# A change to a kernel

A Trainium2 kernel in Tile for eight cores. Each change is traced through the code before it is run; then its result is given, and at the end why.

## The inputs

From the reference program:

~~~python
D_MODEL = 1024
BATCH = 1
SEQ = 512
DEPTH = 1
GRID_W = 64
HEAD_DIM = 64
ATTN_HEADS = 8
ATTN_KV_HEADS = 2
ATTN_GROUP = ATTN_HEADS // ATTN_KV_HEADS
ROPE_THETA = 10000.0
Q_BLOCK = 128
HGRN_HEADS = 8
HGRN_KEY_DIM = 64
HGRN_VAL_DIM = 64
HGRN_CHUNK = 32
ATTN_WIDTH = ATTN_HEADS * HEAD_DIM
KV_WIDTH = ATTN_KV_HEADS * HEAD_DIM
HGRN_KW = HGRN_HEADS * HGRN_KEY_DIM
HGRN_VW = HGRN_HEADS * HGRN_VAL_DIM
D_FF = 2816
NORM_EPS = 1e-6
IN_SPLITS = (ATTN_WIDTH, KV_WIDTH, KV_WIDTH, HGRN_KW, HGRN_KW, HGRN_KW, HGRN_VW, HGRN_VW, D_MODEL, D_MODEL)
IN_WIDTH = 3 * KV_WIDTH + ATTN_WIDTH - KV_WIDTH + 3 * HGRN_KW + 2 * HGRN_VW + 2 * D_MODEL
kernel_name = "hybrid_gqa_axial_hgrn2_macaron"
_drawn_inputs = setup_float32
def setup_float32(seed: int = 0) -> dict:
    key = jax.random.key(0)
    ks = jax.random.split(key, 20)
    f32 = jnp.float32
    def w(k, shape, fan_in):
        return jax.random.normal(k, shape, f32) * (fan_in ** -0.5)
    def gain(k, shape):
        return 1.0 + 0.02 * jax.random.normal(k, shape, f32)
    return {
        "x": jax.random.normal(ks[0], (BATCH, SEQ, D_MODEL), f32),
        "ffn1_norm_g": gain(ks[1], (DEPTH, D_MODEL)),
        "ffn1_w_gate": w(ks[2], (DEPTH, D_MODEL, D_FF), D_MODEL),
        "ffn1_w_up": w(ks[3], (DEPTH, D_MODEL, D_FF), D_MODEL),
        "ffn1_w_down": w(ks[4], (DEPTH, D_FF, D_MODEL), D_FF),
        "mix_norm_g": gain(ks[5], (DEPTH, D_MODEL)),
        "w_in": w(ks[6], (DEPTH, D_MODEL, IN_WIDTH), D_MODEL),
        "q_norm_g": gain(ks[7], (DEPTH, HEAD_DIM)),
        "k_norm_g": gain(ks[8], (DEPTH, HEAD_DIM)),
        "hgrn_lb_logits": 0.1 * jax.random.normal(ks[9], (2, DEPTH + 1, HGRN_KW), f32),
        "hgrn_out_norm_g": gain(ks[10], (DEPTH, HGRN_VW)),
        "w_branch_attn": w(ks[11], (DEPTH, ATTN_WIDTH, D_MODEL), ATTN_WIDTH),
        "w_branch_hgrn": w(ks[12], (DEPTH, HGRN_VW, D_MODEL), HGRN_VW),
        "w_out": w(ks[13], (DEPTH, D_MODEL, D_MODEL), D_MODEL),
        "ffn2_norm_g": gain(ks[14], (DEPTH, D_MODEL)),
        "ffn2_w_gate": w(ks[15], (DEPTH, D_MODEL, D_FF), D_MODEL),
        "ffn2_w_up": w(ks[16], (DEPTH, D_MODEL, D_FF), D_MODEL),
        "ffn2_w_down": w(ks[17], (DEPTH, D_FF, D_MODEL), D_FF),
        "final_norm_g": gain(ks[18], (D_MODEL,)),
    }
def setup_float32(seed=0):
    import zlib
    import numpy as np
    out = dict(_drawn_inputs(seed))
    spreads = {}
    factors = {'ffn1_norm_g': 5.869,
     'mix_norm_g': 5.759,
     'q_norm_g': 8.0,
     'k_norm_g': 8.0,
     'hgrn_lb_logits': 8.0,
     'hgrn_out_norm_g': 8.0,
     'ffn2_norm_g': 7.548,
     'final_norm_g': 2.91}
    for name, (base, spread) in spreads.items():
        noise = np.random.default_rng([zlib.crc32(name.encode()), seed]).standard_normal(out[name].shape)
        drawn = base * np.exp(spread * noise) if base else spread * noise
        out[name] = __import__('jax').numpy.asarray(drawn.astype(out[name].dtype))
    for name, factor in factors.items():
        out[name] = (out[name] * factor).astype(out[name].dtype)
    return out
def setup_inputs():
    return {k: jnp.asarray(v).astype(jnp.bfloat16) for k, v in setup_float32(0).items()}
~~~

## The kernel

This version passes the check below. Parts that the changes do not touch are left out, as marked.

~~~python
import numpy as np
import ml_dtypes
import concourse.bass as bass
from concourse import mybir
from concourse.libnrt import PhysicalAddress, logical_to_physical_core_id, get_dma_mask_from_physical
BF = mybir.dt.bfloat16
F16 = mybir.dt.float16
F32 = mybir.dt.float32
AF = mybir.ActivationFunctionType
OP = mybir.AluOpType
AX = mybir.AxisListType
EPS = 1e-6
def input_shard_spec():
    w4 = ("core_b", "hbm")
    return {
        "x": (None, "core_a", None),
        "ffn1_w_gate": (None, None, w4), "ffn1_w_up": (None, None, w4), "ffn1_w_down": (None, w4, None),
        "ffn2_w_gate": (None, None, w4), "ffn2_w_up": (None, None, w4), "ffn2_w_down": (None, w4, None),
        "w_branch_attn": (None, None, "hbm"), "w_branch_hgrn": (None, None, "hbm"),
        "w_out": (None, "hbm", None),
        "hgrn_lb_logits": (None, None, "hbm"), "hgrn_out_norm_g": (None, "hbm"),
    }
# ... lines 23 to 27 left out
def count(arm, lg):
    base = arm.logical - arm.logical % 8
    ph = logical_to_physical_core_id(base + lg, arm.node_id_4)
    return bin(get_dma_mask_from_physical(ph, arm.pa.phys)).count("1")
# ... lines 32 to 45 left out
    mask = np.zeros((128, 2, 128), ml_dtypes.bfloat16)
# ... lines 47 to 54 left out
def kernel(tc, ins, outs):
    nc = tc.nc
    V, A, T, G, SP = nc.vector, nc.scalar, nc.tensor, nc.gpsimd, nc.sync
# ... lines 58 to 63 left out
    d_pair = nc.inline_tensor((np.tile(eye[:64, :64], (2, 2))).astype(np.float32), name="c_pair")
    d_rope = nc.inline_tensor(rope_consts(), name="c_rope")
    SYNC = mybir.DependencyInfo(mybir.DependencyClass.Sync, mybir.DependencyReason.DATA)
    with tc.sbuf_pool(name="w", bufs=1) as wp, tc.psum_pool(name="ps", bufs=5) as pp:
        def sb(shape, dt, name, tag=None):
            return wp.tile(shape, dt, name=name, tag=tag or name)
        def bank(name, dt=F32, hold=False):
            return pp.tile([128, 512] if dt == F32 else [128, 1024], dt, name=name, tag="hold" if hold else "bank", bufs=3 if hold else 5)
        gates = {}
        def load(out, in_, gate=None):
            d = SP.dma_start(out=out, in_=in_)
            if gate is not None:
                gates.setdefault(gate, []).append(d)
            return d
        def mark(gate, inst):
            for d in gates.pop(gate, ()):
                tc.add_manual_dep(d.ins, inst.ins.name, SYNC, reason="load window " + gate)
# ... lines 81 to 84 left out
        ident = sb([128, 128], BF, "ident")
        gain_r = sb([24, 128], BF, "gain_r")
        xin = sb([128, 2, 1024], BF, "xin", tag="b4")
# ... lines 88 to 94 left out
        A.dma_start(out=ident[:], in_=d_id[:, :])
# ... lines 96 to 135 left out
        msk = sb([128, 2, 128], BF, "msk")
# ... lines 137 to 142 left out
        wba = sb([128, 4, 512], BF, "wba")
        wbh = sb([128, 4, 512], BF, "wbh")
# ... lines 145 to 147 left out
        hng = sb([128, 256], BF, "hng")
# ... lines 149 to 166 left out
        for c in range(2):
            load(fng[64 * c:64 * c + 64, :], ins["final_norm_g"][512 * c:512 * c + 512].partition_broadcast(64), "g7")
        load(pairm[:], d_pair[:, :], "g7")
        r1 = sb([128, 3, 1024], BF, "r1")
        kv = sb([128, 4, 192], F16, "kv")
        rs = sb([128, 3, 2, 2, 66], BF, "rs")
        oa = sb([128, 4, 128], BF, "oa")
        oh = sb([128, 4, 128], BF, "oh")
        r2 = sb([128, 1024], BF, "r2")
        hxo = sb([128, 8, 128], BF, "hxo")
        ryo = sb([128, 8], F32, "ryo")
        x2r = sb([128, 512], BF, "x2r")
        r3 = sb([128, 4, 512], BF, "r3")
        outb = sb([128, 8, 512], BF, "outb")
        nhalf = sb([128, 8], F32, "nhalf")
        ones = sb([128, 128], F32, "ones")
        wu = sb([128, 512], BF, "wu", tag="ex")
        V.memset(wu[:], 0.0)
        G.memset(nhalf[:], -0.5)
        rc2 = sb([128, 3], F32, "rc2")
# ... lines 187 to 194 left out
        def rstd_of(ss, n, scale, name, eng=None):
            o = sb([128, n], F32, name)
            (eng or G).tensor_scalar(out=o[:], in0=ss, scalar1=scale, scalar2=EPS, op0=OP.mult, op1=OP.add)
            G.tensor_tensor(out=o[:], in0=o[:], in1=nhalf[:, 0:n], op=OP.pow)
            return o
        with tc.collective(replica_groups=[list(range(8))],
                           shared_outs=[r1[:], kv[:], rs[:], oa[:], oh[:], r2[:], hxo[:], ryo[:], x2r[:], r3[:], outb[:]], sems=19) as cc, \
                tc.manual_schedule(engines={mybir.EngineType.PE, mybir.EngineType.Activation, mybir.EngineType.DVE, mybir.EngineType.Pool}):
            sem = cc.sems
            POOL = [mybir.EngineType.Pool]
            LAG, NLOC = 3, 5
# ... lines 206 to 208 left out
            def switch(lag=LAG):
                idx = len(sent)
                sent.append({})
                lo, done[0] = done[0], max(done[0], idx - lag + 1)
                for arm in tc.SwitchCoreId(POOL, n=128):
                    key = (arm.logical, arm.pa.phys)
                    for i_ in range(lo, idx - lag + 1):
                        drain(arm, key, i_)
                    yield (arm, idx, key)
# ... lines 218 to 221 left out
            def send(ctx, lg, dst, src, s):
                arm, idx, key = ctx
                pa, mask = peer(arm, lg)
                cc.remote_dma(dst, src, remote_sem=s, pid=pa.pnc, routing_id=pa.rid, dma_engine_mask=mask, local_sem=local[idx % NLOC])
                n_, srcs = sent[idx].get(key, (0, []))
                sent[idx][key] = (n_ + bin(mask).count("1"), srcs + [src])
            def warm(n, name):
                b_ = bank(name, hold=True)
                for _ in range(n):
                    T.matmul(b_[:], lhsT=wu[:, 0:128], rhs=wu[:], start=True, stop=True)
            warm(9, "wua")
# ... lines 233 to 257 left out
            R = sb([128, 256], F32, "R")
# ... lines 259 to 298 left out
            p1 = sb([128, 2, 1024], BF, "p1", tag="a4")
            for j in range(2):
                for n in range(2):
                    bd = bank(f"bd{j}{n}", hold=True)
                    for m in range(6):
                        mw = 128 if m < 5 else 64
                        mm = T.matmul(bd[:], lhsT=hT[0:mw, m, 128 * j:128 * j + 128], rhs=d1[0:mw, m, 512 * n:512 * n + 512],
                                      start=(m == 0), stop=(m == 5))
                        if j == 1 and n == 0 and m == 0:
                            mark("g0", mm)
                    A.activation(p1[:, j, 512 * n:512 * n + 256], bd[:, 0:256], AF.Copy, scale=0.5)
                    V.tensor_scalar(out=p1[:, j, 512 * n + 256:512 * n + 512], in0=bd[:, 256:512], scalar1=0.5, scalar2=None, op0=OP.mult)
                    if j == 1:
                        for ctx in switch():
                            arm = ctx[0]
                            lg = arm.logical % 8
                            send(ctx, lg ^ 1, r1[:, 2, 512 * n:512 * n + 512], p1[:, 1, 512 * n:512 * n + 512], sem[1 + 11 * n])
                            cc.wait_inc(sem[1 + 11 * n], count(arm, lg ^ 1), acquire=[r1[:, 2, 512 * n:512 * n + 512]])
                if j == 0:
                    A.activation(lbt[:], lbd[:].rearrange("p a b -> p (a b)"), AF.Tanh, scale=0.5)
                    V.tensor_scalar(out=lbt[:], in0=lbt[:], scalar1=-0.25, scalar2=-0.25, op0=OP.mult, op1=OP.add)
                    for ctx in switch():
                        arm = ctx[0]
                        lg = arm.logical % 8
                        send(ctx, lg ^ 2, r1[:, lg & 1, :], p1[:, 0, :], sem[0])
                        send(ctx, lg ^ 3, r1[:, lg & 1, :], p1[:, 0, :], sem[0])
                        cc.wait_inc(sem[0], count(arm, lg ^ 2) + count(arm, lg ^ 3), acquire=[r1[:, 0:2, :]])
            def sum_exchange(srcs, gcol, name, gate=None, gate_at=0, halves=True):
                hx = sb([128, 8, 128], BF, name)
                bs = [bank(name + "a"), bank(name + "b")]
                bx = [bank(name + "c", hold=True), bank(name + "d", hold=True)]
                last = len(srcs) - 1
                for i, s_ in enumerate(srcs):
                    for q_ in range(2):
                        for k in range(4 * q_, 4 * q_ + 4):
                            mm = T.matmul(bs[q_][:, 128 * (k % 4):128 * (k % 4) + 128], lhsT=s_[:, 128 * k:128 * k + 128], rhs=ident[:],
                                          start=(i == 0 and k % 4 == 0), stop=(i == last), skip_group_check=True)
                            if gate and i == gate_at and k == 0:
                                mark(gate, mm)
                        if i == last and q_ == 0 and halves:
                            T.matmul(bx[0][:], lhsT=ident[:], rhs=s_[:, 0:512], start=False, stop=True, skip_group_check=True)
                    for q_ in range(2):
                        if not (i == last and q_ == 0 and halves):
                            T.matmul(bx[q_][:], lhsT=ident[:], rhs=s_[:, 512 * q_:512 * q_ + 512], start=(i == 0), stop=(i == last), skip_group_check=True)
                for q_ in range(2):
                    V.tensor_tensor(out=hx[:, 4 * q_:4 * q_ + 4, :], in0=bs[q_][:].rearrange("p (k t) -> p k t", k=4),
                                    in1=gains[:, gcol + 4 * q_:gcol + 4 * q_ + 4].unsqueeze(2).to_broadcast([128, 4, 128]), op=OP.mult)
                ss = sb([128, 2], F32, name + "ss")
                for q_ in range(2):
                    A.activation(junk[:, 512 * q_:512 * q_ + 512], bx[q_][:], AF.Square, accum_out=ss[:, q_:q_ + 1])
                rr_ = sb([128, 2], F32, name + "r")
                V.scalar_tensor_tensor(out=rr_[:], in0=ss[:, 0:1].to_broadcast([128, 2]), scalar=ss[:, 1:2], in1=rc2[:, 0:2], op0=OP.add, op1=OP.mult)
                V.tensor_tensor(out=rr_[:], in0=rr_[:], in1=re2[:, 0:2], op=OP.add)
                G.tensor_tensor(out=rr_[:], in0=rr_[:], in1=nhalf[:, 0:2], op=OP.pow)
                xb = sb([128, 1024], BF, name + "x", tag="j2" if name == "hx2" else name + "x")
                return hx, rr_, xb, bx
            hx1, rx2, x1, bx1 = sum_exchange([xin[:, 1, :], r1[:, 0, :], r1[:, 1, :], p1[:, 1, :], r1[:, 2, :]], 8, "hx1", "g1", 3)
            rx, rxh = rx2[:, 0:1], rx2[:, 1:2]
            def proj(o, w, b_, lo=0):
                for k in range(8):
                    mm = T.matmul(b_[:, lo:lo + w], lhsT=hx1[:, k, :], rhs=wslice(o, w)[:, k, :], start=(k == 0), stop=(k == 7))
                return mm
# ... lines 361 to 377 left out
            nrx = sb([128, 1], F32, "nrx")
# ... lines 379 to 386 left out
            ssq = sb([128, 4], F32, "ssq")
# ... lines 388 to 411 left out
            eQ = sb([128, 2, 2, 256], BF, "eQ")
# ... lines 413 to 418 left out
            sqq = sb([128, 4, 64], F32, "sqq", tag="sgx")
# ... lines 420 to 435 left out
            V.tensor_scalar(out=hi[:], in0=bhi[:, 0:256], scalar1=rx, scalar2=None, op0=OP.mult)
            rope(G, 2, 4, 1)
            G.tensor_tensor(out=qr[:], in0=ra[:, 2:6, :], in1=rb[:, 2:6, :], op=OP.add)
            k3 = sb([128, 512], BF, "k3", tag="kx")
            V.tensor_tensor(out=k3[:], in0=kb[:], in1=eT[:], op=OP.mult)
            def kmm(d, p):
                bk = bank(f"bk{d}{p}")
                mm = T.matmul(bk[:], lhsT=lf[:, 256 * d + 128 * p:256 * d + 128 * p + 128], rhs=hcs[:, d, 0:512], start=True, stop=True)
                A.activation(eK[:, d, p, :], bk[:], AF.Exp)
                return mm
# ... lines 446 to 481 left out
                T.transpose(pq[:, 128 * p:128 * p + 128], qr[:, 2 * p:2 * p + 2, :].rearrange("p a b -> p (a b)"), ident16[:])
            qT = sb([128, 2, 128], F16, "qT")
            V.tensor_copy(qT[:].rearrange("p a b -> p (a b)"), pq[:, 0:256])
            V.tensor_reduce(out=ssq[:], in_=sqq[:], axis=AX.X, op=OP.add)
            rq = rstd_of(ssq[:], 4, 1.0 / 64, "rq", V)
            mx = sb([128, 4], F32, "mx")
            nb = sb([128, 4], F32, "nb")
            sums = sb([128, 4], F32, "sums")
            rsum = sb([128, 4], F32, "rsum")
            qsc = sb([128, 4], F32, "qsc")
            P = sb([128, 4, 512], F16, "P", tag="a4")
            PT = sb([128, 4, 4, 128], F16, "PT", tag="b4")
            q12 = sb([128, 2, 2, 2, 128], BF, "q12", tag="q12x")
            kK = sb([128, 2, 2, 4, 128], BF, "kK", tag="g6")
            bg_ = bank("pg", hold=True)
            proj(1408, 256, bg_)
            def kq(d):
                for p in range(2):
                    V.tensor_tensor(out=kK[:, d, p], in0=eK[:, d, p, :].rearrange("q (n s) -> q n s", n=4),
                                    in1=qkT[:, 2 + 2 * d + p, :].unsqueeze(1).to_broadcast([128, 4, 128]), op=OP.mult)
                    G.tensor_tensor(out=q12[:, d, p], in0=eQ[:, d, p, :].rearrange("q (a t) -> q a t", a=2),
                                    in1=qkT[:, p, :].unsqueeze(1).to_broadcast([128, 2, 128]), op=OP.mult)
            V.tensor_scalar(out=qsc[:], in0=rq[:], scalar1=0.125, scalar2=None, op0=OP.mult)
            bsa = []
            def score(hd):
                e, p = hd % 2, hd // 2
                b_ = bank(f"sa{hd}")
                bsa.append(b_)
                T.matmul(b_[:], lhsT=qT[64 * e:64 * e + 64, p, :], rhs=kv[64 * e:64 * e + 64, :, 0:128], start=True, stop=True)
                V.tensor_reduce(out=mx[:, hd:hd + 1], in_=b_[:], axis=AX.X, op=OP.max)
                V.tensor_scalar(out=nb[:, hd:hd + 1], in0=mx[:, hd:hd + 1], scalar1=qsc[:, hd:hd + 1], scalar2=-1.0, op0=OP.mult, op1=OP.mult)
                A.activation(P[:, hd, :], b_[:], AF.Exp, scale=qsc[:, hd:hd + 1], bias=nb[:, hd:hd + 1], accum_out=sums[:, hd:hd + 1])
            kq(0)
            score(0)
            score(1)
            kq(1)
            bga = bank("pga", hold=True)
            proj(1664, 512, bga)
            score(2)
            score(3)
            sc = [bank("sce"), bank("sco")]
            for d in range(2):
                for p in range(2):
                    for n in range(4):
                        for e in range(2):
                            i = 2 * p + d
                            T.matmul(sc[e][:, 128 * i + 32 * n:128 * i + 32 * n + 32], lhsT=kK[64 * e:64 * e + 64, d, p, n, :],
                                     rhs=q12[64 * e:64 * e + 64, d, p, 0, 32 * n:32 * n + 32], start=True, stop=True)
            sT = sb([128, 2, 2, 2, 128], BF, "sT", tag="thx")
            def pt(pr):
                bt = bank(f"bt{pr}", F16)
                for i in range(8):
                    hd, j = 2 * pr + i // 4, i % 4
                    T.transpose(bt[:, 128 * i:128 * i + 128], P[:, hd, 128 * j:128 * j + 128], ident16[:])
                return bt
            bt0 = pt(0)
            A.activation(PT[:, 0:2].rearrange("q a b c -> q (a b c)"), bt0[:], AF.Copy)
            for e in range(2):
                V.scalar_tensor_tensor(out=sT[:, e].rearrange("q p d t -> q p (d t)"), in0=sc[e][:].rearrange("q (p x) -> q p x", p=2), scalar=1e30,
                                       in1=msk[:].rearrange("q d t -> q (d t)").unsqueeze(1).to_broadcast([128, 2, 256]), op0=OP.min, op1=OP.mult)
            st = sb([128, 2, 2, 64], F32, "st")
            S = sb([128, 2, 2, 64], BF, "S")
            def dec(i):
                return rs[:, i, :, :, 64:65].to_broadcast([128, 2, 2, 64])
            bt1 = pt(1)
            A.activation(PT[:, 2:3].rearrange("q a b c -> q (a b c)"), bt1[:, 0:512], AF.Copy)
            V.tensor_copy(PT[:, 3:4].rearrange("q a b c -> q (a b c)"), bt1[:, 512:1024])
            A.preload_act_table_set("silu_and_others")
            V.reciprocal(rsum[:], sums[:])
            V.tensor_tensor(out=st[:], in0=rs[:, 0, :, :, 0:64], in1=dec(1), op=OP.mult)
            V.tensor_tensor(out=st[:], in0=st[:], in1=rs[:, 1, :, :, 0:64], op=OP.add)
            bh = [bank("bhe"), bank("bho")]
            for e in range(2):
                for p in range(2):
                    hd = 2 * p + e
                    o_ = bh[e][:, 64 * p:64 * p + 64]
                    for d in range(2):
                        T.matmul(o_, lhsT=sT[:, e, p, d, :], rhs=hi[:, 64 * hd:64 * hd + 64], start=(d == 0 and p == 0), stop=False, skip_group_check=True)
            bo = bank("bo")
            for hd in range(4):
                for j in range(4):
                    T.matmul(bo[:, 64 * hd:64 * hd + 64], lhsT=PT[:, hd, j, :], rhs=kv[:, j, 128:192], start=(j == 0), stop=(j == 3))
            ob = sb([128, 4, 64], BF, "ob")
            V.tensor_tensor(out=st[:], in0=st[:], in1=dec(2), op=OP.mult)
            V.tensor_tensor(out=S[:], in0=st[:], in1=rs[:, 2, :, :, 0:64], op=OP.add)
            V.tensor_tensor(out=ob[:], in0=bo[:, 0:256].rearrange("q (a b) -> q a b", a=4), in1=rsum[:].unsqueeze(2).to_broadcast([128, 4, 64]), op=OP.mult)
            sgn = sb([128, 256], F32, "sgn", tag="sgx")
            A.activation(sgn[:], bg_[:, 0:256], AF.Silu, scale=rx)
            tga = sb([128, 512], BF, "tga")
            A.activation(tga[:], bga[:], AF.Tanh, scale=rxh)
            for p in range(2):
                for e in range(2):
                    for d in range(2):
                        mm = T.matmul(bh[e][:, 64 * p:64 * p + 64], lhsT=q12[64 * e:64 * e + 64, d, p, 1, :], rhs=S[64 * e:64 * e + 64, d, p, :],
                                      start=False, stop=(d == 1), skip_group_check=True)
            mark("g4", mm)
            po = bank("po", BF)
            for p in range(2):
                T.transpose(po[:, 128 * p:128 * p + 128], ob[:, 2 * p:2 * p + 2, :].rearrange("q a b -> q (a b)"), ident[:])
            so = sb([128, 2, 2, 64], F32, "so")
            sso = sb([128, 4], F32, "sso")
            of = sb([128, 2, 2, 64], F32, "of", tag="ehx")
            bhv = [bh[e][:, 0:128].rearrange("q (p x) -> q p x", p=2) for e in range(2)]
            for e in range(2):
                A.activation(so[:, :, e, :], bhv[e], AF.Square)
            V.tensor_copy(oa[:, 0:2, :].rearrange("q a b -> q (a b)"), po[:, 0:256])
            V.tensor_tensor(out=sgn[:], in0=sgn[:], in1=hng[:], op=OP.mult)
            V.tensor_reduce(out=sso[:], in_=so[:].rearrange("q a b c -> q (a b) c"), axis=AX.X, op=OP.add)
            for ctx in switch():
                arm = ctx[0]
                lg = arm.logical % 8
                send(ctx, lg ^ 1, oa[:, 2:4, :], oa[:, 0:2, :], sem[4])
                cc.wait_inc(sem[4], count(arm, lg ^ 1), acquire=[oa[:, 2:4, :]])
            ro = rstd_of(sso[:], 4, 1.0 / 64, "ro", V)
            for e in range(2):
                V.tensor_tensor(out=of[:, :, e, :], in0=bhv[e], in1=sgn[:].rearrange("q (p e x) -> q p e x", p=2, e=2)[:, :, e, :], op=OP.mult)
            bgb = bank("pgb", hold=True)
            proj(2176, 512, bgb)
            tgb = sb([128, 512], BF, "tgb")
            A.activation(tgb[:], bgb[:], AF.Tanh, scale=rxh)
            og = sb([128, 256], BF, "og")
            V.tensor_tensor(out=og[:].rearrange("q (a b) -> q a b", a=4), in0=of[:].rearrange("q a b c -> q (a b) c"), in1=ro[:].unsqueeze(2).to_broadcast([128, 4, 64]), op=OP.mult)
            ph = bank("pho", BF)
# ... lines 605 to 609 left out
                lg = arm.logical % 8
                send(ctx, lg ^ 1, oh[:, 2:4, :], oh[:, 0:2, :], sem[5])
                cc.wait_inc(sem[5], count(arm, lg ^ 1), acquire=[oh[:, 2:4, :]])
            ya = bank("ya")
            yh = bank("yh")
            for b_, o_, w_ in ((ya, oa, wba), (yh, oh, wbh)):
                for k in range(4):
                    mm = T.matmul(b_[:], lhsT=o_[:, k, :], rhs=w_[:, k, :], start=(k == 0), stop=(k == 3))
                    if k == 0 and b_ is ya:
                        mark("g5", mm)
            m1 = sb([128, 512], BF, "m1", tag="ex")
            m2 = sb([128, 512], BF, "m2", tag="kx")
            V.scalar_tensor_tensor(out=m1[:], in0=tga[:], scalar=1.0, in1=ya[:], op0=OP.add, op1=OP.mult)
            for q_ in range(2):
                V.scalar_tensor_tensor(out=m2[:, 256 * q_:256 * q_ + 256], in0=tgb[:, 256 * q_:256 * q_ + 256], scalar=1.0, in1=yh[:, 256 * q_:256 * q_ + 256], op0=OP.add, op1=OP.mult)
            pm = [bank("pma"), bank("pmb")]
            mT = sb([128, 4, 128], BF, "mT")
            for q_ in range(2):
                for k in range(2 * q_, 2 * q_ + 2):
                    for i, m_ in enumerate((m1, m2)):
                        T.matmul(pm[q_][:, 128 * (k % 2):128 * (k % 2) + 128], lhsT=m_[:, 128 * k:128 * k + 128], rhs=ident[:],
                                 start=(i == 0), stop=(i == 1))
                A.activation(mT[:, 2 * q_:2 * q_ + 2].rearrange("q a b -> q (a b)"), pm[q_][:, 0:256], AF.Copy, scale=0.5)
            p2 = sb([128, 1024], BF, "p2", tag="q12x")
            for n in range(2):
# ... lines 635 to 639 left out
                for ctx in switch():
                    arm = ctx[0]
                    lg = arm.logical % 8
                    send(ctx, lg ^ 1, r2[:, 512 * n:512 * n + 512], p2[:, 512 * n:512 * n + 512], sem[6 + 5 * n])
                    cc.wait_inc(sem[6 + 5 * n], count(arm, lg ^ 1), acquire=[r2[:, 512 * n:512 * n + 512]])
            hx2, ry2, x2, bx2 = sum_exchange([x1, p2, r2], 16, "hx2", "g6", 2)
            ry = ry2[:, 0:1]
            for ctx in switch():
# ... lines 648 to 667 left out
            def gu(j, c):
                hx, r_ = ((hxo, ryo[:, 0:1]), (hx2, ry))[j]
                bb_ = [bank(f"bg2{j}{c}"), bank(f"bu2{j}{c}")]
                for i in range(2):
                    for k in range(8):
                        mm = T.matmul(bb_[i][:, 0:352], lhsT=hx[:, k, :], rhs=gu2[c][:, i, k, :], start=(k == 0), stop=(k == 7))
                o = 352 * c
                A.activation(s2[:, j, o:o + 352], bb_[0][:, 0:352], AF.Silu, scale=r_)
                V.scalar_tensor_tensor(out=h2[:, j, o:o + 352], in0=bb_[1][:, 0:352], scalar=r_, in1=s2[:, j, o:o + 352], op0=OP.mult, op1=OP.mult)
                return mm
            def tr(j):
                bt2 = bank(f"bt2{j}", BF)
                for m in range(6):
                    mw = 128 if m < 5 else 64
                    T.transpose(bt2[0:mw, 128 * m:128 * m + 128], h2[:, j, 128 * m:128 * m + mw], ident[:])
                V.tensor_copy(h2T[:, j, 0:5, :].rearrange("q a b -> q (a b)"), bt2[:, 0:640])
                V.tensor_copy(h2T[0:64, j, 5, :], bt2[0:64, 640:768])
            p3 = sb([128, 2, 1024], BF, "p3", tag="a4")
            def down(j):
                for n in range(2):
                    bd2 = bank(f"bd2{j}{n}", hold=True)
                    for m in range(6):
                        mw = 128 if m < 5 else 64
                        T.matmul(bd2[:], lhsT=h2T[0:mw, j, m, :], rhs=d2[0:mw, m, 512 * n:512 * n + 512], start=(m == 0), stop=(m == 5))
                    A.activation(p3[:, j, 512 * n:512 * n + 256], bd2[:, 0:256], AF.Copy, scale=0.5)
                    V.tensor_scalar(out=p3[:, j, 512 * n + 256:512 * n + 512], in0=bd2[:, 256:512], scalar1=0.5, scalar2=None, op0=OP.mult)
                    for ctx in switch():
                        arm = ctx[0]
                        lg = arm.logical % 8
                        for t_ in range(4):
                            if ((t_ >> 1) == ((lg >> 1) & 1)) == (j == 1):
                                send(ctx, (lg & 4) | t_, r3[64 * n:64 * n + 64, lg & 3, :],
                                     p3[64 * (t_ & 1):64 * (t_ & 1) + 64, j, 512 * n:512 * n + 512], sem[9])
                        if j == 1 and n == 1:
                            cc.wait_inc(sem[9], sum(2 * count(arm, (lg & 4) | t_) for t_ in range(4)), acquire=[r3[:]])
# ... lines 703 to 705 left out
            gu(0, 0)
            tr(1)
            gu(0, 1)
            tr(0)
            fin = bank("fin")
            T.matmul(fin[:], lhsT=ident[:], rhs=x2r[:], start=True, stop=False)
            down(0)
            down(1)
            for t_ in range(4):
                T.matmul(fin[:], lhsT=ident[:], rhs=r3[:, t_, :], start=False, stop=(t_ == 3))
            ssf = sb([128, 1], F32, "ssf")
# ... lines 717 to 735 left out
~~~

## The check

Each version is built for the chip and then run in the instruction-level simulator with its race detector on. The run must end, and the outputs must be finite and agree with the reference within bounds. A version can fail by a data race, a semaphore race, a deadlock, NaN or inf, wrong values, a read of memory that it has not written, or a refusal by the build. The simulator fills memory that was never written with NaN and refuses most reads of bytes that still belong to an earlier tile. Tile gives a tile its slot at its first write; tiles of one tag take their slots in the order in which the code first writes them, while other ready work may be reordered; a deadlock over slots is found when the kernel is built.

## Change 1, to the kernel above

~~~diff
--- before.py
+++ after.py
@@ -167,12 +167,13 @@
         for c in range(2):
             load(fng[64 * c:64 * c + 64, :], ins["final_norm_g"][512 * c:512 * c + 512].partition_broadcast(64), "g7")
         load(pairm[:], d_pair[:, :], "g7")
-        r1 = sb([128, 3, 1024], BF, "r1")
+        ra1 = [sb([128, 512], BF, f"ra1{n}") for n in range(2)]
+        rb1 = [sb([128, 512], BF, f"rb1{n}") for n in range(2)]
         kv = sb([128, 4, 192], F16, "kv")
         rs = sb([128, 3, 2, 2, 66], BF, "rs")
         oa = sb([128, 4, 128], BF, "oa")
         oh = sb([128, 4, 128], BF, "oh")
-        r2 = sb([128, 1024], BF, "r2")
+        r2 = [sb([128, 512], BF, f"r2{n}") for n in range(2)]
         hxo = sb([128, 8, 128], BF, "hxo")
         ryo = sb([128, 8], F32, "ryo")
         x2r = sb([128, 512], BF, "x2r")
@@ -180,7 +181,7 @@
         outb = sb([128, 8, 512], BF, "outb")
         nhalf = sb([128, 8], F32, "nhalf")
         ones = sb([128, 128], F32, "ones")
-        wu = sb([128, 512], BF, "wu", tag="ex")
+        wu = sb([128, 512], BF, "wu")
         V.memset(wu[:], 0.0)
         G.memset(nhalf[:], -0.5)
         rc2 = sb([128, 3], F32, "rc2")
@@ -198,7 +199,7 @@
             G.tensor_tensor(out=o[:], in0=o[:], in1=nhalf[:, 0:n], op=OP.pow)
             return o
         with tc.collective(replica_groups=[list(range(8))],
-                           shared_outs=[r1[:], kv[:], rs[:], oa[:], oh[:], r2[:], hxo[:], ryo[:], x2r[:], r3[:], outb[:]], sems=19) as cc, \
+                           shared_outs=[ra1[0][:], ra1[1][:], rb1[0][:], rb1[1][:], kv[:], rs[:], oa[:], oh[:], r2[0][:], r2[1][:], hxo[:], ryo[:], x2r[:], r3[:], outb[:]], sems=20) as cc, \
                 tc.manual_schedule(engines={mybir.EngineType.PE, mybir.EngineType.Activation, mybir.EngineType.DVE, mybir.EngineType.Pool}):
             sem = cc.sems
             POOL = [mybir.EngineType.Pool]
@@ -225,8 +226,8 @@
                 cc.remote_dma(dst, src, remote_sem=s, pid=pa.pnc, routing_id=pa.rid, dma_engine_mask=mask, local_sem=local[idx % NLOC])
                 n_, srcs = sent[idx].get(key, (0, []))
                 sent[idx][key] = (n_ + bin(mask).count("1"), srcs + [src])
-            def warm(n, name):
-                b_ = bank(name, hold=True)
+            def warm(n, name, hold=True):
+                b_ = bank(name, hold=hold)
                 for _ in range(n):
                     T.matmul(b_[:], lhsT=wu[:, 0:128], rhs=wu[:], start=True, stop=True)
             warm(9, "wua")
@@ -299,47 +300,52 @@
             p1 = sb([128, 2, 1024], BF, "p1", tag="a4")
             for j in range(2):
                 for n in range(2):
+                    c_ = slice(512 * n, 512 * n + 512)
                     bd = bank(f"bd{j}{n}", hold=True)
                     for m in range(6):
                         mw = 128 if m < 5 else 64
                         mm = T.matmul(bd[:], lhsT=hT[0:mw, m, 128 * j:128 * j + 128], rhs=d1[0:mw, m, 512 * n:512 * n + 512],
-                                      start=(m == 0), stop=(m == 5))
+                                      start=(m == 0), stop=(j == 0 and m == 5))
                         if j == 1 and n == 0 and m == 0:
                             mark("g0", mm)
-                    A.activation(p1[:, j, 512 * n:512 * n + 256], bd[:, 0:256], AF.Copy, scale=0.5)
-                    V.tensor_scalar(out=p1[:, j, 512 * n + 256:512 * n + 512], in0=bd[:, 256:512], scalar1=0.5, scalar2=None, op0=OP.mult)
                     if j == 1:
-                        for ctx in switch():
-                            arm = ctx[0]
-                            lg = arm.logical % 8
-                            send(ctx, lg ^ 1, r1[:, 2, 512 * n:512 * n + 512], p1[:, 1, 512 * n:512 * n + 512], sem[1 + 11 * n])
-                            cc.wait_inc(sem[1 + 11 * n], count(arm, lg ^ 1), acquire=[r1[:, 2, 512 * n:512 * n + 512]])
+                        T.matmul(bd[:], lhsT=ident[:], rhs=ra1[n][:], start=False, stop=True)
+                    sc_ = 1.0 if j == 0 else 0.5
+                    A.activation(p1[:, j, 512 * n:512 * n + 256], bd[:, 0:256], AF.Copy, scale=sc_)
+                    V.tensor_scalar(out=p1[:, j, 512 * n + 256:512 * n + 512], in0=bd[:, 256:512], scalar1=sc_, scalar2=None, op0=OP.mult)
+                    for ctx in switch():
+                        arm = ctx[0]
+                        lg = arm.logical % 8
+                        if j == 0:
+                            send(ctx, lg ^ 2, ra1[n][:], p1[:, 0, c_], sem[0 if n == 0 else 13 + 6])
+                            cc.wait_inc(sem[0 if n == 0 else 13 + 6], count(arm, lg ^ 2), acquire=[ra1[n][:]])
+                        else:
+                            send(ctx, lg ^ 1, rb1[n][:], p1[:, 1, c_], sem[1 if n == 0 else 12])
+                            cc.wait_inc(sem[1 if n == 0 else 12], count(arm, lg ^ 1), acquire=[rb1[n][:]])
                 if j == 0:
                     A.activation(lbt[:], lbd[:].rearrange("p a b -> p (a b)"), AF.Tanh, scale=0.5)
                     V.tensor_scalar(out=lbt[:], in0=lbt[:], scalar1=-0.25, scalar2=-0.25, op0=OP.mult, op1=OP.add)
-                    for ctx in switch():
-                        arm = ctx[0]
-                        lg = arm.logical % 8
-                        send(ctx, lg ^ 2, r1[:, lg & 1, :], p1[:, 0, :], sem[0])
-                        send(ctx, lg ^ 3, r1[:, lg & 1, :], p1[:, 0, :], sem[0])
-                        cc.wait_inc(sem[0], count(arm, lg ^ 2) + count(arm, lg ^ 3), acquire=[r1[:, 0:2, :]])
+            def col(s_, o, w):
+                return s_[o // 512][:, o % 512:o % 512 + w] if isinstance(s_, list) else s_[:, o:o + w]
             def sum_exchange(srcs, gcol, name, gate=None, gate_at=0, halves=True):
                 hx = sb([128, 8, 128], BF, name)
                 bs = [bank(name + "a"), bank(name + "b")]
                 bx = [bank(name + "c", hold=True), bank(name + "d", hold=True)]
                 last = len(srcs) - 1
                 for i, s_ in enumerate(srcs):
+                    if i == last:
+                        warm(3, name + "w")
                     for q_ in range(2):
                         for k in range(4 * q_, 4 * q_ + 4):
-                            mm = T.matmul(bs[q_][:, 128 * (k % 4):128 * (k % 4) + 128], lhsT=s_[:, 128 * k:128 * k + 128], rhs=ident[:],
+                            mm = T.matmul(bs[q_][:, 128 * (k % 4):128 * (k % 4) + 128], lhsT=col(s_, 128 * k, 128), rhs=ident[:],
                                           start=(i == 0 and k % 4 == 0), stop=(i == last), skip_group_check=True)
                             if gate and i == gate_at and k == 0:
                                 mark(gate, mm)
                         if i == last and q_ == 0 and halves:
-                            T.matmul(bx[0][:], lhsT=ident[:], rhs=s_[:, 0:512], start=False, stop=True, skip_group_check=True)
+                            T.matmul(bx[0][:], lhsT=ident[:], rhs=col(s_, 0, 512), start=False, stop=True, skip_group_check=True)
                     for q_ in range(2):
                         if not (i == last and q_ == 0 and halves):
-                            T.matmul(bx[q_][:], lhsT=ident[:], rhs=s_[:, 512 * q_:512 * q_ + 512], start=(i == 0), stop=(i == last), skip_group_check=True)
+                            T.matmul(bx[q_][:], lhsT=ident[:], rhs=col(s_, 512 * q_, 512), start=(i == 0), stop=(i == last), skip_group_check=True)
                 for q_ in range(2):
                     V.tensor_tensor(out=hx[:, 4 * q_:4 * q_ + 4, :], in0=bs[q_][:].rearrange("p (k t) -> p k t", k=4),
                                     in1=gains[:, gcol + 4 * q_:gcol + 4 * q_ + 4].unsqueeze(2).to_broadcast([128, 4, 128]), op=OP.mult)
@@ -352,7 +358,7 @@
                 G.tensor_tensor(out=rr_[:], in0=rr_[:], in1=nhalf[:, 0:2], op=OP.pow)
                 xb = sb([128, 1024], BF, name + "x", tag="j2" if name == "hx2" else name + "x")
                 return hx, rr_, xb, bx
-            hx1, rx2, x1, bx1 = sum_exchange([xin[:, 1, :], r1[:, 0, :], r1[:, 1, :], p1[:, 1, :], r1[:, 2, :]], 8, "hx1", "g1", 3)
+            hx1, rx2, x1, bx1 = sum_exchange([xin[:, 1, :], p1[:, 1, :], rb1], 8, "hx1", "g1", 1)
             rx, rxh = rx2[:, 0:1], rx2[:, 1:2]
             def proj(o, w, b_, lo=0):
                 for k in range(8):
@@ -436,6 +442,8 @@
             V.tensor_scalar(out=hi[:], in0=bhi[:, 0:256], scalar1=rx, scalar2=None, op0=OP.mult)
             rope(G, 2, 4, 1)
             G.tensor_tensor(out=qr[:], in0=ra[:, 2:6, :], in1=rb[:, 2:6, :], op=OP.add)
+            V.tensor_reduce(out=ssq[:], in_=sqq[:], axis=AX.X, op=OP.add)
+            rq = rstd_of(ssq[:], 4, 1.0 / 64, "rq", V)
             k3 = sb([128, 512], BF, "k3", tag="kx")
             V.tensor_tensor(out=k3[:], in0=kb[:], in1=eT[:], op=OP.mult)
             def kmm(d, p):
@@ -482,8 +490,6 @@
                 T.transpose(pq[:, 128 * p:128 * p + 128], qr[:, 2 * p:2 * p + 2, :].rearrange("p a b -> p (a b)"), ident16[:])
             qT = sb([128, 2, 128], F16, "qT")
             V.tensor_copy(qT[:].rearrange("p a b -> p (a b)"), pq[:, 0:256])
-            V.tensor_reduce(out=ssq[:], in_=sqq[:], axis=AX.X, op=OP.add)
-            rq = rstd_of(ssq[:], 4, 1.0 / 64, "rq", V)
             mx = sb([128, 4], F32, "mx")
             nb = sb([128, 4], F32, "nb")
             sums = sb([128, 4], F32, "sums")
@@ -495,13 +501,16 @@
             kK = sb([128, 2, 2, 4, 128], BF, "kK", tag="g6")
             bg_ = bank("pg", hold=True)
             proj(1408, 256, bg_)
+            eg = sb([128, 256], F32, "eg", tag="ehx")
+            A.activation(eg[:], bg_[:, 0:256], AF.Exp, scale=nrx[:, 0:1])
+            A.activation(eg[:], eg[:], AF.Ln, bias=1.0)
+            A.activation(eg[:], eg[:], AF.Exp, scale=-1.0)
             def kq(d):
                 for p in range(2):
                     V.tensor_tensor(out=kK[:, d, p], in0=eK[:, d, p, :].rearrange("q (n s) -> q n s", n=4),
                                     in1=qkT[:, 2 + 2 * d + p, :].unsqueeze(1).to_broadcast([128, 4, 128]), op=OP.mult)
-                    G.tensor_tensor(out=q12[:, d, p], in0=eQ[:, d, p, :].rearrange("q (a t) -> q a t", a=2),
+                    (V if d == 0 else G).tensor_tensor(out=q12[:, d, p], in0=eQ[:, d, p, :].rearrange("q (a t) -> q a t", a=2),
                                     in1=qkT[:, p, :].unsqueeze(1).to_broadcast([128, 2, 128]), op=OP.mult)
-            V.tensor_scalar(out=qsc[:], in0=rq[:], scalar1=0.125, scalar2=None, op0=OP.mult)
             bsa = []
             def score(hd):
                 e, p = hd % 2, hd // 2
@@ -509,47 +518,56 @@
                 bsa.append(b_)
                 T.matmul(b_[:], lhsT=qT[64 * e:64 * e + 64, p, :], rhs=kv[64 * e:64 * e + 64, :, 0:128], start=True, stop=True)
                 V.tensor_reduce(out=mx[:, hd:hd + 1], in_=b_[:], axis=AX.X, op=OP.max)
-                V.tensor_scalar(out=nb[:, hd:hd + 1], in0=mx[:, hd:hd + 1], scalar1=qsc[:, hd:hd + 1], scalar2=-1.0, op0=OP.mult, op1=OP.mult)
-                A.activation(P[:, hd, :], b_[:], AF.Exp, scale=qsc[:, hd:hd + 1], bias=nb[:, hd:hd + 1], accum_out=sums[:, hd:hd + 1])
+            def nbexp(pr):
+                V.scalar_tensor_tensor(out=nb[:, 2 * pr:2 * pr + 2], in0=mx[:, 2 * pr:2 * pr + 2], scalar=-1.0, in1=qsc[:, 2 * pr:2 * pr + 2], op0=OP.mult, op1=OP.mult)
+                for hd in range(2 * pr, 2 * pr + 2):
+                    A.activation(P[:, hd, :], bsa[hd][:], AF.Exp, scale=qsc[:, hd:hd + 1], bias=nb[:, hd:hd + 1], accum_out=sums[:, hd:hd + 1])
+            st = sb([128, 2, 2, 64], F32, "st")
+            S = sb([128, 2, 2, 64], BF, "S")
+            def dec(i):
+                return rs[:, i, :, :, 64:65].to_broadcast([128, 2, 2, 64])
+            V.tensor_scalar(out=qsc[:], in0=rq[:], scalar1=0.125, scalar2=None, op0=OP.mult)
             kq(0)
             score(0)
             score(1)
             kq(1)
-            bga = bank("pga", hold=True)
-            proj(1664, 512, bga)
-            score(2)
-            score(3)
+            sgn = sb([128, 256], F32, "sgn", tag="sgx")
+            V.scalar_tensor_tensor(out=sgn[:], in0=bg_[:, 0:256], scalar=rx, in1=eg[:], op0=OP.mult, op1=OP.mult)
+            G.tensor_tensor(out=sgn[:], in0=sgn[:], in1=hng[:], op=OP.mult)
             sc = [bank("sce"), bank("sco")]
-            for d in range(2):
+            def smm(d):
                 for p in range(2):
                     for n in range(4):
                         for e in range(2):
                             i = 2 * p + d
                             T.matmul(sc[e][:, 128 * i + 32 * n:128 * i + 32 * n + 32], lhsT=kK[64 * e:64 * e + 64, d, p, n, :],
                                      rhs=q12[64 * e:64 * e + 64, d, p, 0, 32 * n:32 * n + 32], start=True, stop=True)
+            smm(0)
+            nbexp(0)
+            bga = bank("pga", hold=True)
+            proj(1664, 512, bga)
+            smm(1)
+            score(2)
+            G.tensor_tensor(out=st[:], in0=rs[:, 0, :, :, 0:64], in1=dec(1), op=OP.mult)
+            G.tensor_tensor(out=st[:], in0=st[:], in1=rs[:, 1, :, :, 0:64], op=OP.add)
+            G.tensor_tensor(out=st[:], in0=st[:], in1=dec(2), op=OP.mult)
+            G.tensor_tensor(out=S[:], in0=st[:], in1=rs[:, 2, :, :, 0:64], op=OP.add)
+            bgb = bank("pgb", hold=True)
+            proj(2176, 512, bgb)
             sT = sb([128, 2, 2, 2, 128], BF, "sT", tag="thx")
+            def mask(e):
+                V.scalar_tensor_tensor(out=sT[:, e].rearrange("q p d t -> q p (d t)"), in0=sc[e][:].rearrange("q (p x) -> q p x", p=2), scalar=1e30,
+                                       in1=msk[:].rearrange("q d t -> q (d t)").unsqueeze(1).to_broadcast([128, 2, 256]), op0=OP.min, op1=OP.mult)
             def pt(pr):
                 bt = bank(f"bt{pr}", F16)
                 for i in range(8):
                     hd, j = 2 * pr + i // 4, i % 4
                     T.transpose(bt[:, 128 * i:128 * i + 128], P[:, hd, 128 * j:128 * j + 128], ident16[:])
                 return bt
-            bt0 = pt(0)
-            A.activation(PT[:, 0:2].rearrange("q a b c -> q (a b c)"), bt0[:], AF.Copy)
-            for e in range(2):
-                V.scalar_tensor_tensor(out=sT[:, e].rearrange("q p d t -> q p (d t)"), in0=sc[e][:].rearrange("q (p x) -> q p x", p=2), scalar=1e30,
-                                       in1=msk[:].rearrange("q d t -> q (d t)").unsqueeze(1).to_broadcast([128, 2, 256]), op0=OP.min, op1=OP.mult)
-            st = sb([128, 2, 2, 64], F32, "st")
-            S = sb([128, 2, 2, 64], BF, "S")
-            def dec(i):
-                return rs[:, i, :, :, 64:65].to_broadcast([128, 2, 2, 64])
-            bt1 = pt(1)
-            A.activation(PT[:, 2:3].rearrange("q a b c -> q (a b c)"), bt1[:, 0:512], AF.Copy)
-            V.tensor_copy(PT[:, 3:4].rearrange("q a b c -> q (a b c)"), bt1[:, 512:1024])
-            A.preload_act_table_set("silu_and_others")
-            V.reciprocal(rsum[:], sums[:])
-            V.tensor_tensor(out=st[:], in0=rs[:, 0, :, :, 0:64], in1=dec(1), op=OP.mult)
-            V.tensor_tensor(out=st[:], in0=st[:], in1=rs[:, 1, :, :, 0:64], op=OP.add)
+            mask(0)
+            mask(1)
+            score(3)
+            nbexp(1)
             bh = [bank("bhe"), bank("bho")]
             for e in range(2):
                 for p in range(2):
@@ -557,48 +575,28 @@
                     o_ = bh[e][:, 64 * p:64 * p + 64]
                     for d in range(2):
                         T.matmul(o_, lhsT=sT[:, e, p, d, :], rhs=hi[:, 64 * hd:64 * hd + 64], start=(d == 0 and p == 0), stop=False, skip_group_check=True)
-            bo = bank("bo")
-            for hd in range(4):
-                for j in range(4):
-                    T.matmul(bo[:, 64 * hd:64 * hd + 64], lhsT=PT[:, hd, j, :], rhs=kv[:, j, 128:192], start=(j == 0), stop=(j == 3))
-            ob = sb([128, 4, 64], BF, "ob")
-            V.tensor_tensor(out=st[:], in0=st[:], in1=dec(2), op=OP.mult)
-            V.tensor_tensor(out=S[:], in0=st[:], in1=rs[:, 2, :, :, 0:64], op=OP.add)
-            V.tensor_tensor(out=ob[:], in0=bo[:, 0:256].rearrange("q (a b) -> q a b", a=4), in1=rsum[:].unsqueeze(2).to_broadcast([128, 4, 64]), op=OP.mult)
-            sgn = sb([128, 256], F32, "sgn", tag="sgx")
-            A.activation(sgn[:], bg_[:, 0:256], AF.Silu, scale=rx)
-            tga = sb([128, 512], BF, "tga")
-            A.activation(tga[:], bga[:], AF.Tanh, scale=rxh)
             for p in range(2):
                 for e in range(2):
                     for d in range(2):
                         mm = T.matmul(bh[e][:, 64 * p:64 * p + 64], lhsT=q12[64 * e:64 * e + 64, d, p, 1, :], rhs=S[64 * e:64 * e + 64, d, p, :],
                                       start=False, stop=(d == 1), skip_group_check=True)
-            mark("g4", mm)
-            po = bank("po", BF)
-            for p in range(2):
-                T.transpose(po[:, 128 * p:128 * p + 128], ob[:, 2 * p:2 * p + 2, :].rearrange("q a b -> q (a b)"), ident[:])
             so = sb([128, 2, 2, 64], F32, "so")
             sso = sb([128, 4], F32, "sso")
             of = sb([128, 2, 2, 64], F32, "of", tag="ehx")
             bhv = [bh[e][:, 0:128].rearrange("q (p x) -> q p x", p=2) for e in range(2)]
+            bt0 = pt(0)
+            V.tensor_copy(PT[:, 0:2].rearrange("q a b c -> q (a b c)"), bt0[:])
             for e in range(2):
                 A.activation(so[:, :, e, :], bhv[e], AF.Square)
-            V.tensor_copy(oa[:, 0:2, :].rearrange("q a b -> q (a b)"), po[:, 0:256])
-            V.tensor_tensor(out=sgn[:], in0=sgn[:], in1=hng[:], op=OP.mult)
             V.tensor_reduce(out=sso[:], in_=so[:].rearrange("q a b c -> q (a b) c"), axis=AX.X, op=OP.add)
-            for ctx in switch():
-                arm = ctx[0]
-                lg = arm.logical % 8
-                send(ctx, lg ^ 1, oa[:, 2:4, :], oa[:, 0:2, :], sem[4])
-                cc.wait_inc(sem[4], count(arm, lg ^ 1), acquire=[oa[:, 2:4, :]])
             ro = rstd_of(sso[:], 4, 1.0 / 64, "ro", V)
             for e in range(2):
                 V.tensor_tensor(out=of[:, :, e, :], in0=bhv[e], in1=sgn[:].rearrange("q (p e x) -> q p e x", p=2, e=2)[:, :, e, :], op=OP.mult)
-            bgb = bank("pgb", hold=True)
-            proj(2176, 512, bgb)
-            tgb = sb([128, 512], BF, "tgb")
-            A.activation(tgb[:], bgb[:], AF.Tanh, scale=rxh)
+            bt1 = pt(1)
+            mark("g4", mm)
+            A.activation(PT[:, 2:3].rearrange("q a b c -> q (a b c)"), bt1[:, 0:512], AF.Copy)
+            A.preload_act_table_set("silu_and_others")
+            V.tensor_copy(PT[:, 3:4].rearrange("q a b c -> q (a b c)"), bt1[:, 512:1024])
             og = sb([128, 256], BF, "og")
             V.tensor_tensor(out=og[:].rearrange("q (a b) -> q a b", a=4), in0=of[:].rearrange("q a b c -> q (a b) c"), in1=ro[:].unsqueeze(2).to_broadcast([128, 4, 64]), op=OP.mult)
             ph = bank("pho", BF)
@@ -610,23 +608,43 @@
                 lg = arm.logical % 8
                 send(ctx, lg ^ 1, oh[:, 2:4, :], oh[:, 0:2, :], sem[5])
                 cc.wait_inc(sem[5], count(arm, lg ^ 1), acquire=[oh[:, 2:4, :]])
+            V.reciprocal(rsum[:], sums[:])
+            bo = bank("bo")
+            for hd in range(4):
+                for j in range(4):
+                    T.matmul(bo[:, 64 * hd:64 * hd + 64], lhsT=PT[:, hd, j, :], rhs=kv[:, j, 128:192], start=(j == 0), stop=(j == 3))
+            ob = sb([128, 4, 64], BF, "ob")
+            V.tensor_tensor(out=ob[:], in0=bo[:, 0:256].rearrange("q (a b) -> q a b", a=4), in1=rsum[:].unsqueeze(2).to_broadcast([128, 4, 64]), op=OP.mult)
+            po = bank("po", BF)
+            for p in range(2):
+                T.transpose(po[:, 128 * p:128 * p + 128], ob[:, 2 * p:2 * p + 2, :].rearrange("q a b -> q (a b)"), ident[:])
+            V.tensor_copy(oa[:, 0:2, :].rearrange("q a b -> q (a b)"), po[:, 0:256])
+            for ctx in switch():
+                arm = ctx[0]
+                lg = arm.logical % 8
+                send(ctx, lg ^ 1, oa[:, 2:4, :], oa[:, 0:2, :], sem[4])
+                cc.wait_inc(sem[4], count(arm, lg ^ 1), acquire=[oa[:, 2:4, :]])
+            tga = sb([128, 512], BF, "tga")
+            A.activation(tga[:], bga[:], AF.Tanh, scale=rxh)
+            tgb = sb([128, 512], BF, "tgb")
+            A.activation(tgb[:], bgb[:], AF.Tanh, scale=rxh)
             ya = bank("ya")
             yh = bank("yh")
-            for b_, o_, w_ in ((ya, oa, wba), (yh, oh, wbh)):
+            for b_, o_, w_ in ((yh, oh, wbh), (ya, oa, wba)):
                 for k in range(4):
                     mm = T.matmul(b_[:], lhsT=o_[:, k, :], rhs=w_[:, k, :], start=(k == 0), stop=(k == 3))
-                    if k == 0 and b_ is ya:
+                    if k == 0 and b_ is yh:
                         mark("g5", mm)
             m1 = sb([128, 512], BF, "m1", tag="ex")
             m2 = sb([128, 512], BF, "m2", tag="kx")
-            V.scalar_tensor_tensor(out=m1[:], in0=tga[:], scalar=1.0, in1=ya[:], op0=OP.add, op1=OP.mult)
+            V.scalar_tensor_tensor(out=m2[:], in0=tgb[:], scalar=1.0, in1=yh[:], op0=OP.add, op1=OP.mult)
             for q_ in range(2):
-                V.scalar_tensor_tensor(out=m2[:, 256 * q_:256 * q_ + 256], in0=tgb[:, 256 * q_:256 * q_ + 256], scalar=1.0, in1=yh[:, 256 * q_:256 * q_ + 256], op0=OP.add, op1=OP.mult)
+                V.scalar_tensor_tensor(out=m1[:, 256 * q_:256 * q_ + 256], in0=tga[:, 256 * q_:256 * q_ + 256], scalar=1.0, in1=ya[:, 256 * q_:256 * q_ + 256], op0=OP.add, op1=OP.mult)
             pm = [bank("pma"), bank("pmb")]
             mT = sb([128, 4, 128], BF, "mT")
             for q_ in range(2):
                 for k in range(2 * q_, 2 * q_ + 2):
-                    for i, m_ in enumerate((m1, m2)):
+                    for i, m_ in enumerate((m2, m1)):
                         T.matmul(pm[q_][:, 128 * (k % 2):128 * (k % 2) + 128], lhsT=m_[:, 128 * k:128 * k + 128], rhs=ident[:],
                                  start=(i == 0), stop=(i == 1))
                 A.activation(mT[:, 2 * q_:2 * q_ + 2].rearrange("q a b -> q (a b)"), pm[q_][:, 0:256], AF.Copy, scale=0.5)
@@ -640,8 +658,8 @@
                 for ctx in switch():
                     arm = ctx[0]
                     lg = arm.logical % 8
-                    send(ctx, lg ^ 1, r2[:, 512 * n:512 * n + 512], p2[:, 512 * n:512 * n + 512], sem[6 + 5 * n])
-                    cc.wait_inc(sem[6 + 5 * n], count(arm, lg ^ 1), acquire=[r2[:, 512 * n:512 * n + 512]])
+                    send(ctx, lg ^ 1, r2[n][:], p2[:, 512 * n:512 * n + 512], sem[6 + 5 * n])
+                    cc.wait_inc(sem[6 + 5 * n], count(arm, lg ^ 1), acquire=[r2[n][:]])
             hx2, ry2, x2, bx2 = sum_exchange([x1, p2, r2], 16, "hx2", "g6", 2)
             ry = ry2[:, 0:1]
             for ctx in switch():
@@ -683,8 +701,8 @@
                 V.tensor_copy(h2T[:, j, 0:5, :].rearrange("q a b -> q (a b)"), bt2[:, 0:640])
                 V.tensor_copy(h2T[0:64, j, 5, :], bt2[0:64, 640:768])
             p3 = sb([128, 2, 1024], BF, "p3", tag="a4")
-            def down(j):
-                for n in range(2):
+            def down(j, n):
+                if True:
                     bd2 = bank(f"bd2{j}{n}", hold=True)
                     for m in range(6):
                         mw = 128 if m < 5 else 64
@@ -706,11 +724,13 @@
             gu(0, 0)
             tr(1)
             gu(0, 1)
+            down(1, 0)
             tr(0)
+            down(0, 0)
+            down(0, 1)
+            down(1, 1)
             fin = bank("fin")
             T.matmul(fin[:], lhsT=ident[:], rhs=x2r[:], start=True, stop=False)
-            down(0)
-            down(1)
             for t_ in range(4):
                 T.matmul(fin[:], lhsT=ident[:], rhs=r3[:, t_, :], start=False, stop=(t_ == 3))
             ssf = sb([128, 1], F32, "ssf")
~~~

### Trace

1. Hunks in order.
 - `r1` becomes `ra1[2]` and `rb1[2]`; `r2` becomes a list; `wu` leaves tag "ex"; `shared_outs` follows; `sems=20`; `warm` gains `hold`.
 - First exchange: four switches, `sem[0]`, `sem[19]`, `sem[1]`, `sem[12]`; an extra identity matmul into `bd`; scale 1.0 for j=0.
 - `sum_exchange`: `col`, and `warm(3, name + "w")` in a hold bank; gate_at 3 becomes 1 for hx1.
 - The `ssq`/`rq` lines move up; Silu becomes Exp, Ln, Exp in `eg` (tag "ehx").
 - `score` is split with `nbexp`; `smm`, `mask`, the `st`/`S` chain on Pool, `pgb` earlier, and the bank order are rearranged.
 - The oh exchange precedes the oa exchange; yh precedes ya; m2 precedes m1; `g4` and `g5` marks move.
 - `down(j, n)` is split and reordered; `fin` comes later.

2. Arithmetic of the exchange. Before, core 0 summed its own p1[:,1], core 1's p1[:,1], and p1[:,0] of cores 2 and 3. Now core 0 gets core 2's p1[:,0] in `ra1`, adds it by `T.matmul(bd[:], lhsT=ident[:], rhs=ra1[n][:], start=False, stop=True)`, and sends the sum to core 1. Core 1 does the same with core 3. The total is the same four terms. Is the half applied once? j=0 is sent with scale 1.0, added before scaling, then 0.5 covers both. For j=1, `stop=(j == 0 and m == 5)` leaves the group open for the identity, whose K is 128 and N is 512, one bank. Values agree apart from rounding.

3. Semaphores. Each of sems 0, 19, 1, 12 gets one send from one peer and one wait for `count(arm, lg ^ 2)` or `count(arm, lg ^ 1)`. `sems=20` makes index 19 legal, and the old total of 19 allowed at most 18, so no old line can use 19. Could both halves fill one wait? They have different semaphores. `sem[6 + 5 * n]` gives 6 and 11, unchanged and disjoint from these.

4. Local semaphores and source reuse. There is one more switch. With the default lag the drained range at idx ends at idx-3, so idx-5 was drained at least two switches before its slot `idx % NLOC` returns. `p1` (tag "a4") is reused by `P`: the last p1 send used to be drained at the second following switch, and still is (a+3 drained at a+5). The body of `drain` is left out; the distance is what the printed code decides, and it has not changed.

5. Exchange order. Does Pool block itself? It sends half 0, waits for half 0 from lg^2, then sends half 1. All cores do this symmetrically, and each send needs only ACT and DVE copies of bd00, bd01. For j=1 PE needs `ra1[n]`, acquired earlier in Pool order. No cycle. `ra1` and `rb1` are written only remotely and are read only after the acquire.

6. `sum_exchange`. For hx1 `last` is 2, and sources are xin, p1, rb1; `col` on rb1 with o=640, w=128 gives rb1[1][:,128:256]. g1 sits on p1 at i=1, the same source as before. `warm` reads `wu`: had it stayed in "ex", m1 could hold that slot, but `wu` now has its own tag. Hold banks: hx1c, hx1d, hx1w are three of three; hx1w takes a bd slot whose readers produced p1, already needed at i=1. For hx2 the pga and pgb readers, tga and tgb, come before. The warm bank is not read, so nothing stale escapes.

7. Space. `r1` 6144 bytes becomes 4096; `wu` adds 1024; `eg` is 1024 in a tag where `of` is 1024 too. The sum falls or stays.

8. Moved `ssq`. The question is whether `sqq` is written before the new place. It is declared at line 419; its writer is in a left-out range (420 to 435, or 446 to 481). The printed `rope` and `qr` lines do not write it. The verdict does not rest on it. `sgn` shares "sgx" with it, and its first write comes after the reduce in DVE order.

9. `eg`. exp(nrx·g), then Ln with bias 1, then exp(-ln) gives a sigmoid if `nrx` is -rx; its definition is left out. Overflow: a gain near 5.8 on a unit-variance projection gives values of tens at most, and exp stays finite in fp32. `sgn` then is rx·g·sigmoid, reading one PSUM operand. The Trainium skill's ScalarE page says Exp and Ln share a table set, and that a load is placed before each activation that needs one. `of` takes the "ehx" slot after the DVE read of eg, which is earlier on the same engine. The older "ehx" tile is left out; no printed line after eg reads one.

10. "bank" slots, five. First writes: sa0, sa1, sce, sco, sa2, sa3, bhe, bho, bt0, bt1, pho, bo, po, yh, ya.
 - sa3 needs sa0 freed: `nbexp(0)` on ACT needs mx, qsc and the eg chain, all before PE's sa3.
 - bhe needs sa1, freed likewise. bho needs sce, freed by `mask(0)`; DVE reaches it after the sa2 reduce, and sa2 is before pgb on PE.
 - bt0 needs sco (`mask(1)`). bt1 needs sa2, pho needs sa3, both freed by `nbexp(1)`, which waits only on the sa3 reduce.
 - bo needs bhe, freed by `so` and `of`, which wait on PE's earlier bh matmuls. po needs bho, the same.
 - Hold: pg is freed by the `sgn` line, pga and pgb by tga and tgb. Three fit.
 No cycle in that list.

11. Pool order: q12 d=1, sgn·hng, four `st`/`S` ops, then pow for ro. S feeds the bh matmuls. `rs` must already have been acquired, since every line between 481 and its old read is printed and holds no such wait. Does hng arrive? If its load were gated by g4, marked on the last bh matmul, Pool would wait on hng, S would wait on Pool, and the matmul on S: a cycle. Its load is in 149 to 166 (left out); it is declared next to the branch weights, ahead of the g7 loads. No printed line gives it g4. All the new Pool operands are SBUF, legal for an engine without PSUM access.

12. bh accumulation. `start=(d == 0 and p == 0)` clears each bank once; p=1 columns overwrite on clear bits, and the S matmuls add. In the skill's PSUM terms, one `first_mm` per bank is the permitted idiom. The removed bo group between them used another bank. The smm tiles finish each in one matmul, so clears by later starts lose nothing. e=0 and e=1 row tiles write different banks.

13. `nb` is -mx·qsc, as before, now by one op on [128,2] per pair. `mark("g4", mm)` still names the last S matmul: `pt` binds no mm, and `proj` has its own. g5 on yh's first matmul still follows it on PE. pm adds m2 then m1; the sum is unchanged.

14. oh then oa: sem[5] and sem[4] each keep one send and one wait, and yh first uses the first arrival. `rsum` is taken after all four sums.

15. `down`: order (1,0), (0,0), (0,1), (1,1). `tr(1)` precedes (1,0), `tr(0)` precedes (0,0). sem[9] is waited only in (1,1), which is still last, for two arrivals from each of four sources; this agrees with the sends. r3 is read after. x2r's acquire does not move with `fin`; its wait is not in the removed lines.

16. Weighing. No fault is established. Exposed places are the unseen load gate of hng and the unseen writer of sqq. The riskiest new access is the identity matmul reading `ra1[n]`, closed by `cc.wait_inc(sem[0 if n == 0 else 13 + 6], count(arm, lg ^ 2), acquire=[ra1[n][:]])`. The forecast is a pass.

Verdict before the run: it passes the check (chance of passing: 75 in 100).

### Result

The version passed the check.

## Why change 1 passed

A near version deadlocked:

~~~text
concourse.bass_interp.DeadlockException: Deadlock detected!
Tile eT_1721 (needed by I-1722, InstActivation from kernel.py::416) is waiting for a slot of tag 'ex' of pool 'w' (bufs=1); all of that tag's slots are held by wu_197.
If the tiles on a line above must be live at the same time, raise bufs= for their tag or give some of them another tag.
Core 0, ins I-153, InstDMACopy from kernel.py::74 deadlocked waiting for instruction I-2421, InstMatmult from kernel.py::467 to complete in instruction I-153
Core 0, ins I-156, InstDMACopy from kernel.py::74 deadlocked waiting for instruction I-2421, InstMatmult from kernel.py::467 to complete in instruction I-156
[cut]
~~~

From that version to this one:

~~~diff
--- before.py
+++ after.py
@@ -182,5 +182,5 @@
         nhalf = sb([128, 8], F32, "nhalf")
         ones = sb([128, 128], F32, "ones")
-        wu = sb([128, 512], BF, "wu", tag="ex")
+        wu = sb([128, 512], BF, "wu")
         V.memset(wu[:], 0.0)
         G.memset(nhalf[:], -0.5)
~~~

The place that could most easily have broken is the warm-up operand. The change adds `warm(3, name + "w")` inside `sum_exchange`, and `sum_exchange` runs for hx1 and again for hx2. Each call reads `wu` through `lhsT=wu[:, 0:128], rhs=wu[:]`, so `wu` stays live until the hx2 call.

In the near version `wu` still had `tag="ex"` in pool `w` with `bufs=1`. The message says `eT_1721` waits for a slot of tag 'ex' and that all of that tag's slots are held by `wu_197`. `eT` must get the slot before the mixer can proceed: `k3` is computed from `eT`, and the hx2 sum depends on the mixer's result through `p2` and `r2`. Its warm matmuls read only `wu`, but the code puts them behind the matmuls on `p2`. So `wu` could be released only after work that itself needed `eT`. The two DMA lines in the message, waiting for I-2421, are likely gated loads caught behind the same stop.

The line that keeps it right is `wu = sb([128, 512], BF, "wu")`: with its own tag, `wu` can live on while `eT`, and later `m1`, take the "ex" slot. In the kernel before the change, the only printed read of `wu` is `warm(9, "wua")`, ahead of the mixer, which is why sharing was harmless there. The rule comes from the code (`bufs=1`, one tag) and the message.

On a chip. No chip run of this version is shown, and a pass in the simulator leaves that open.

The trace in hindsight. The forecast was right. Step 6 decided it: it saw that `wu` left "ex" because `warm` now reads it late. Its account of the fault is wrong: "m1 could hold that slot" makes a later tile the holder, while in the message `wu` is the holder and `eT`, which comes before `m1`, is the tile that waits.

Step 4's "There is one more switch" is right: the first exchange had three switches (one for j=0, two for j=1) and now has four. The printed range gives the drain distance, but what `drain` waits for is left out.

Step 5 is false where Pool "waits for half 0 from lg^2, then sends half 1" and where `ra1[n]` is "acquired earlier in Pool order". By default `cc.wait_inc` only announces a count and holds no engine; the identity matmul that reads `ra1[n]` is what waits for it. The conclusion that there is no cycle stands.

Step 10's list omits `pma`, `pmb`, `bw0`, `bw1`, the hx2 banks and later ones. Steps 8, 9 and 11 rested on left-out lines (the writer of `sqq`, `nrx`, the gate of `hng`); the pass settles these doubts for the simulator only.

To carry over. When a change adds a late read of a tile that shares a one-slot tag, list every tile of that tag first written between its old last read and its new one, and check whether the new read depends on, or is queued behind, work that needs any of them.
